# A change to a kernel

A Trainium2 kernel in raw Bass. Each change is traced through the code before it is run; then its result is given, and at the end why.

## The inputs

From the reference program:

~~~python
D_MODEL = 1024
BATCH = 1
SEQ = 512
DEPTH = 2
N_MIXERS = 2
N_HGRN_LAYERS = (DEPTH + 1) // 2
N_DSA_LAYERS = DEPTH // 2
HGRN_EXPAND = 128
HGRN_HEADS = D_MODEL // HGRN_EXPAND
HGRN_DK = HGRN_EXPAND
HGRN_DV = D_MODEL // HGRN_HEADS
HGRN_CHUNK = 32
ATT_HEADS = 16
ATT_HEAD_DIM = D_MODEL // ATT_HEADS
ATT_KV_HEADS = 2
ATT_GROUP = ATT_HEADS // ATT_KV_HEADS
IDX_HEADS = 8
IDX_HEAD_DIM = 64
TOPK_MAX = 256
Q_BLOCK = 128
DSA_SPLITS = (ATT_HEADS * ATT_HEAD_DIM, ATT_KV_HEADS * ATT_HEAD_DIM, ATT_KV_HEADS * ATT_HEAD_DIM,
              IDX_HEADS * IDX_HEAD_DIM, IDX_HEAD_DIM, IDX_HEADS)
DSA_IN_WIDTH = sum(DSA_SPLITS)
REL_BUCKETS = 32
REL_MAX_DIST = 128
D_FF = 2816
CONV_WIDTH = 3
EPS = 1e-6
NEG_BIG = -1e30
TINY = 1e-30
N_MIXERS_2 = 3
GRID_W = 64
N_HEADS = 16
HEAD_DIM = D_MODEL // N_HEADS
N_KV_HEADS = 4
ROPE_THETA = 10000.0
HY_ORDER = 2
HY_EMB_DIM = 33
HY_FILTER_WIDTH = 64
HY_FAST_DECAY = 0.3
HY_SLOW_DECAY = 1.5
HY_TARGET = 1e-2
S5_GROUP = 16
def setup_inputs(seed=0):
    out = dict(first_inputs(seed))
    for name, value in second_inputs(seed + 1).items():
        if name != "x":
            out[name + "_2"] = value
    return out
def setup_inputs(seed=0):
    import zlib
    import numpy as np
    out = dict(_drawn_inputs(seed))
    spreads = {}
    factors = {'rel_bias': 4.501,
     'ffn_conv_b': 3.834,
     'norm1_g_2': 4.652,
     'norm2_g_2': 6.547,
     'final_g_2': 2.957,
     'attn_q_gain_2': 8.0,
     'attn_k_gain_2': 8.0,
     'hy_conv_b_2': 4.749,
     'hy_f_b1_2': 4.105,
     'hy_f_b2_2': 3.017,
     'hy_f_freq_2': 8.0,
     'ffn_conv_b_2': 8.0}
    for name, (base, spread) in spreads.items():
        noise = np.random.default_rng([zlib.crc32(name.encode()), seed]).standard_normal(out[name].shape)
        drawn = base * np.exp(spread * noise) if base else spread * noise
        out[name] = __import__('jax').numpy.asarray(drawn.astype(out[name].dtype))
    for name, factor in factors.items():
        out[name] = (out[name] * factor).astype(out[name].dtype)
    return out
~~~

## The kernel

This version passes the check below. Parts that the changes do not touch are left out, as marked.

~~~python
import math
from contextlib import ExitStack
import numpy as np
import concourse.bass as bass
from concourse import mybir
F = mybir.dt.float32
R = mybir.dt.float32r
ALU = mybir.AluOpType
ACTF = mybir.ActivationFunctionType
AX_X = mybir.AxisListType.X
MUL, ADD, SUB = ALU.mult, ALU.add, ALU.subtract
L = 512
# ... lines 13 to 24 left out
GROUPS = ((0, 4), (4, 8), (8, 11))
# ... lines 26 to 39 left out
def shape_constants():
    f32 = np.float32
    c = {}
    c["ident"] = np.eye(128, dtype=f32)
    s, t = np.meshgrid(np.arange(128), np.arange(128), indexing="ij")
    masks = []
# ... lines 46 to 52 stand in the diff
    dist = np.maximum(511 - np.arange(640), 0)
    nf = np.maximum(dist, 16).astype(f32)
    large = 16 + (np.log(nf / f32(16)) / f32(math.log(8.0)) * f32(16)).astype(np.int32)
    bucket = np.where(dist < 16, dist, np.minimum(large, 31))
    c["onehot"] = (np.arange(32)[:, None] == bucket[None, :]).astype(f32)
    n_freq = 16
    inv = (f32(1.0) / (f32(10000.0) ** (np.arange(n_freq, dtype=f32) / f32(n_freq)))).astype(f32)
    pos = np.arange(L)
    ang = np.concatenate([(pos // 64).astype(f32)[:, None] * inv, (pos % 64).astype(f32)[:, None] * inv], axis=1)
# ... lines 62 to 90 left out
class Engine:
    def __init__(self, sem):
        self.sem, self.count, self.ops, self.seen = sem, 0, [], {}
    def wait(self, *marks):
        for m in marks:
            if m is None:
                continue
            if isinstance(m, list):
                self.wait(*m)
                continue
            sem, value = m
            if self.seen.get(sem, 0) < value:
                self.seen[sem] = value
                self.ops.append(lambda e, s=sem, v=value: e.wait_ge(s, v))
    def quiet(self, fn, *marks):
        self.wait(*marks)
        self.ops.append(fn)
    def run(self, fn, *marks):
        self.wait(*marks)
        self.count += 1
        self.ops.append(lambda e: fn(e).then_inc(self.sem, 1))
        return (self.sem, self.count)
    def dma(self, sem, total, out, in_, *marks):
        self.wait(*marks)
        self.ops.append(lambda e: e.dma_start(out, in_).then_inc(sem, 16))
# ... lines 116 to 118 left out
def stream_plan(A):
    items = []
    def cols(w, c0, n, k0=0, k1=None):
        v = w.rearrange("(k p) n -> p k n", p=128)
        return v[:, k0:(k1 if k1 is not None else v.shape[1]), c0:c0 + n]
    def w(name, *parts):
        placed, at = [], 0
        for p in parts:
            placed.append((p, at))
            at += p.shape[2]
        items.append(dict(kind="w", name=name, parts=placed, kt=parts[0].shape[1], n=at))
# ... lines 130 to 132 left out
    def ffn(up, down):
        for gi, (p0, p1) in enumerate(GROUPS):
            for p in range(p0, p1):
                w("gate", cols(up, 256 * p, 256))
                w("up", cols(up, DFF + 256 * p, 256))
                if gi and p == p0:
                    q0, q1 = GROUPS[gi - 1]
                    for j in range(4):
                        w("down", cols(down, 256 * j, 256, 2 * q0, 2 * q1))
        q0, q1 = GROUPS[-1]
        for j in range(4):
            w("down", cols(down, 256 * j, 256, 2 * q0, 2 * q1))
# ... lines 145 to 155 left out
    for n in SPLITS:
        o.append(o[-1] + n)
# ... lines 158 to 177 left out
    items.append(dict(kind="hold", name="hold"))
    for _ in range(3):
        items.append(dict(kind="rawhold", name="rawhold"))
# ... lines 181 to 183 left out
def build(nc, A, out, stop=99):
    ctx = ExitStack()
    with ctx:
        names = [0]
        def sb(shape, dt=F, stack=ctx):
            names[0] += 1
            return stack.enter_context(nc.sbuf_tensor(f"sb{names[0]}", list(shape), dt))
        def semaphore(name):
            return ctx.enter_context(nc.semaphore(name))
        PE, ACT, DVE, POOL, SP = (Engine(semaphore(f"s_{n}")) for n in ("pe", "act", "dve", "pool", "sp"))
        s_out = semaphore("s_out")
        ps = [ctx.enter_context(nc.psum_tensor(f"ps{b}", [128, 512], F)) for b in range(8)]
        pfree = [[] for _ in range(8)]
        x = sb([128, NT, L])
        hh, hl = sb([128, NT, L], R), sb([128, NT, L], R)
        raw = [sb([128, CW]) for _ in range(NRAW)]
        wh = [sb([128, CW], R) for _ in range(NW)]
        wl = [sb([128, CW], R) for _ in range(NW)]
        vec = sb([128, NVEC])
        ident, ones = sb([128, 128]), sb([128, 128])
        sq = [sb([128, L]) for _ in range(2)]
        rb = [sb([128, L]) for _ in range(2)]
# ... lines 206 to 212 stand in the diff
        def v(name, i=0, n=1):
            a, m = VEC[name]
            assert i + n <= m
            return vec[:, a + i:a + i + n]
        def load(dst, src, *marks, eng=None):
            s = semaphore(f"ld{names[0]}_{len(loads)}")
            loads.append(s)
            return (eng or SP).dma(s, 16, dst, src, *marks)
# ... lines 221 to 224 left out
        rfree = [[] for _ in range(NRAW)]
        rheld = [False] * NRAW
        wfree = [[] for _ in range(NW)]
# ... lines 228 to 237 left out
        at = dict(issue=0, split=0, take=0)
        def pump():
            while True:
                moved = False
                if at["issue"] < len(items):
                    it = items[at["issue"]]
                    r = it["r"]
                    if r is None:
# ... lines 246 to 257 left out
                if at["split"] < at["issue"]:
                    it = items[at["split"]]
                    if it["kind"] == "rawhold":
                        at["split"] += 1
                        moved = True
                    elif not wheld[it["w"]]:
                        s = it["w"]
                        wheld[s] = True
                        it["free"] = wfree[s]
                        if it["kind"] == "w":
# ... lines 268 to 271 left out
                            lo = POOL.run(lambda e, s=s, r=r, n=n: e.tensor_tensor(
# ... lines 273 to 276 left out
                        at["split"] += 1
# ... lines 278 to 280 left out
        def take(name):
            while True:
# ... lines 283 to 285 left out
                assert at["split"] >= at["take"], name
# ... lines 287 to 299 left out
        hfree = [[] for _ in range(NT)]
        def product(o, pairs, first, last, **kw):
            for i, ((ah, al), (bh, bl)) in enumerate(pairs):
                f, l = first and i == 0, last and i == len(pairs) - 1
                PE.quiet(lambda e, o=o, a=al, b=bh, f=f: e.matmul(o, a, b, start=f, stop=False, **kw))
                PE.quiet(lambda e, o=o, a=ah, b=bl: e.matmul(o, a, b, start=False, stop=False, **kw))
                m = lambda e, o=o, a=ah, b=bh, l=l: e.matmul(o, a, b, start=False, stop=l, **kw)
# ... lines 307 to 309 left out
        def project(it, banks, xh=None, xl=None, ready=None):
# ... lines 311 to 318 left out
            for k in range(it["kt"]):
                PE.wait(ready(k))
                for j, bk in enumerate(banks):
# ... lines 322 to 324 left out
                    marks.append(m)
# ... lines 326 to 337 left out
        def split(hi, lo, src, *marks, eng=None):
            a = ACT.run(lambda e: e.activation(hi, src, ACTF.Copy), *marks)
            b = (eng or DVE).run(lambda e: e.tensor_tensor(lo, src, hi.bitcast(F), SUB), a)
            return [a, b]
# ... lines 342 to 363 left out
        def inverse_rms(bank, n, done, heads=1):
# ... lines 365 to 371 left out
            m = DVE.run(lambda e: e.tensor_copy(wide, rc[i][:, 0:w].unsqueeze(2).broadcast_to([128, w, 128 // heads])), m, rbfree[i])
            return i, m
        def spread_rms(bank, im):
            i, m = im
            PE.wait(m, pfree[bank])
            for tt in range(4):
                f = mm(ps[bank][:, 128 * tt:128 * tt + 128], rb[i][:, 128 * tt:128 * tt + 128], ident[:, :], skip_group_check=True)
# ... lines 379 to 384 left out
        def normalise(gain, shift=None):
            r = spread_rms(STAT, inverse_rms(STAT, D, stat["m"]))
            for j in range(NT):
# ... lines 388 to 391 left out
                if shift is not None:
                    m = DVE.run(lambda e, j=j, t=t: e.tensor_scalar(t[:, :], t[:, :], shift(j), None, ADD), m)
                hready[j] = split(hh[:, j, :], hl[:, j, :], t[:, :], m, hfree[j])
                htfree[j % 2] = hready[j]
        def add_residual(it, scale=None, stats=True, **kw):
            for j0 in range(0, NT, 2):
# ... lines 398 to 404 left out
                for i in range(2):
                    j = j0 + i
                    b = banks[i]
                    if scale is None:
# ... lines 409 to 420 left out
        def fence():
            return [e.last() for e in (PE, ACT, DVE, POOL)] + stores
        m_x = None
        st = ExitStack()
        xt = sb([128, 4, D], stack=st)
        m_xt = [load(xt[:, t, :], A["x"][0].rearrange("(t p) d -> p t d", p=128)[:, t, :]) for t in range(4)]
        m_id = load(ident[:, :], A["c_ident"])
        pump()
        m_vec = load(vec[:, :], A["vec"], eng=ACT)
        m_ones = POOL.run(lambda e: e.memset(ones[:, :], 1.0))
        m_eps = POOL.run(lambda e: e.memset(eps[:, :], EPS))
# ... lines 432 to 435 left out
        for j in range(NT):
            b = j % 4
            PE.wait(pfree[b])
            for t in range(4):
                fn = lambda e, b=b, t=t, j=j: e.transpose(ps[b][:, 128 * t:128 * t + 128], xt[:, t, 128 * j:128 * j + 128], ident[:, :])
# ... lines 441 to 450 left out
        st = ExitStack()
        start = fence()
        oh, relb, bv = sb([32, 640], stack=st), sb([32, 16], stack=st), sb([16, 640], stack=st)
        m_oh = load(oh[:, :], A["c_onehot"], start, eng=ACT)
        m_rb = load(relb[:, :], A["rel_bias"], start, eng=ACT)
        m_bv = []
        for i in range(2):
            b = 4 + i
            m = PE.run(mm(ps[b][0:16, 0:320], relb[:, :], oh[:, 320 * i:320 * i + 320]), m_oh, m_rb, pfree[b])
            m_bv.append(DVE.run(lambda e, b=b, i=i: e.tensor_copy(bv[:, 320 * i:320 * i + 320], ps[b][0:16, 0:320]), m, start))
            pfree[b] = [m_bv[-1]]
        m_scratch = load(scratch.ap(), bv[:, :].unsqueeze(1).broadcast_to([16, 128, 640]), m_bv, eng=ACT)
        stores.append(m_scratch)
# ... lines 464 to 471 left out
        def hgrn():
            st = ExitStack()
            begin = [fence(), m_scratch]
            NE = 4
            I = sb([128, 4, D], stack=st)
            M = sb([128, 8, L], stack=st)
            E = [sb([128, L], stack=st) for _ in range(NE)]
# ... lines 479 to 485 stand in the diff
                it = take("i")
                for tt in range(4):
                    b = tt
                    PE.wait(pfree[b])
# ... lines 490 to 492 left out
                    m = ACT.run(lambda e, b=b, tt=tt, c=c: e.copy(I[:, tt, 256 * c:256 * c + 256], ps[b][:, 0:256]), m, *begin)
                    pfree[b] = [m]
                    i_ready.append(m)
                pump()
            sg_ready = []
            for c in range(4):
# ... lines 499 to 502 left out
                for i in range(2):
                    j, b = 2 * c + i, banks[i]
                    m = ACT.run(lambda e, j=j, b=b: e.activation(M[:, j, :], ps[b][:, :], ACTF.Sigmoid), done[i], *begin)
                    m = DVE.run(lambda e, j=j, b=b: e.tensor_tensor(M[:, j, :], M[:, j, :], ps[b][:, :], MUL), m)
                    pfree[b] = [m]
                    sg_ready.append(m)
# ... lines 509 to 512 left out
            efree = [[] for _ in range(NE)]
            qk_free, px_free, s_free, so_free = [[], []], [[], []], [[], []], []
            kw = dict(skip_group_check=True)
# ... lines 516 to 522 left out
            def head_inputs(h, done):
                i = h % 2
                f = ACT.run(lambda e: e.activation(P[i][:, :], ps[0][:, :], ACTF.Sigmoid), done[0], px_free[i], *begin)
                k = ACT.run(lambda e: e.activation(K[i][:, :], ps[0][:, :], ACTF.Sigmoid, scale=-1.0), qk_free[i])
                q = ACT.run(lambda e: e.copy(Q[i][:, :], ps[1][:, :]), done[1])
                pfree[0], pfree[1] = [k], [q]
                return dict(h=h, f=f, k=k, q=q)
            def prepare(g):
                h, i = g["h"], g["h"] % 2
                g["x"] = POOL.run(lambda e: e.memset(X[i][:, :], 1.0), px_free[i], *begin)
                a = DVE.run(lambda e: e.tensor_scalar(P[i][:, :], P[i][:, :], lbt[:, 3, h:h + 1], lbt[:, 2, h:h + 1], MUL, ADD), g["f"], m_lb)
                g["k"] = DVE.run(lambda e: e.tensor_scalar(K[i][:, :], K[i][:, :], lbt[:, 3, h:h + 1], None, MUL), g["k"])
                g["p"] = DVE.run(lambda e: e.tensor_scalar(P[i][:, :], P[i][:, :], TINY, None, ALU.max), a)
            def level(g, n):
# ... lines 537 to 539 left out
                Ev, Qv, Kv, Pv, Xv = (halves(t, n) for t in (E[s], Q[i], K[i], P[i], X[i]))
                a = DVE.run(lambda e: e.tensor_tensor(Ev[:, :, 1, :], Qv[:, :, 1, :], Pv[:, :, 1, :], MUL), g["q"], g["p"], efree[s])
                b = DVE.run(lambda e: e.tensor_tensor(Ev[:, :, 0, :], Kv[:, :, 0, :], Xv[:, :, 0, :], MUL), g["k"], g["x"])
                if n < 8:
                    bl, nb = 1 << n, 256 >> n
                    g["x"] = POOL.run(lambda e: e.tensor_tensor(
                        Xv[:, :, 0, :], Xv[:, :, 0, :], Pv[:, :, 1, bl - 1:bl].broadcast_to([128, nb, bl]), MUL), g["p"], b)
                    g["p"] = POOL.run(lambda e: e.tensor_tensor(
                        Pv[:, :, 1, :], Pv[:, :, 1, :], Pv[:, :, 0, bl - 1:bl].broadcast_to([128, nb, bl]), MUL), a, g["x"])
# ... lines 549 to 551 left out
            def level_scores(g, n, sm):
# ... lines 553 to 556 left out
                if n is None:
                    PE.wait(g["q"], g["k"])
                    a_, b_ = K[i], Q[i]
# ... lines 560 to 572 left out
                if n is None:
# ... lines 574 to 577 left out
            def collect(g, n, bk, p):
                i = g["h"] % 2
                if n == 8:
                    m = ACT.run(lambda e: e.copy(SO[:, 0:512], ps[bk][:, :]), p, so_free, *begin)
                    g["far"].append(m)
                elif n == 7:
# ... lines 584 to 591 stand in the diff
                        m = DVE.run(lambda e: e.tensor_tensor(o, src, mask, MUL), p, s_free[i], m_masks)
                    else:
                        m = DVE.run(lambda e: e.copy_predicated(o, mask.bitcast(mybir.dt.uint32), src), p, g["near"])
                    g["near"] = m
                pfree[bk] = [m]
# ... lines 597 to 623 left out
            def head_output(g):
# ... lines 625 to 630 left out
                m_ready.append(m)
# ... lines 632 to 637 left out
            for h in range(8):
# ... lines 639 to 647 left out
                for i, n in enumerate(ORDER):
                    if n is not None:
# ... lines 650 to 652 left out
                    queue.append((n, bk, p))
# ... lines 654 to 668 left out
            for j in range(NT):
                hready[j] = split(hh[:, j, :], hl[:, j, :], M[:, j, :], m_ready[j], last, eng=POOL if j % 2 else DVE)
            it = take("out")
            done = add_residual(it)
            for j in range(NT):
                hfree[j] = [done]
            st.close()
        ADA = [(l, j, half) for l in range(2) for j in range(24) for half in range(2)]
        NADA = 3
# ... lines 678 to 684 stand in the diff
                return
            ada_at["load"] += 1
            l, j, half = ADA[n]
            s = n % NADA
            view = A["ada_w_2"][l].rearrange("(k p) n -> p k n", p=128)[:, 4 * half:4 * half + 4, 256 * j:256 * j + 256]
            ada_land[n] = ACT.dma(s_ada[s], 16 * (n // NADA + 1), slots[s][:, :].rearrange("p (k n) -> p k n", n=256), view, ada_free[s])
        def ada_step(slots):
            n = ada_at["use"]
            if n == ada_at["load"]:
# ... lines 694 to 706 stand in the diff
            ada_last[0] = m
            ada_free[n % NADA] = [m]
            if half:
                ada_sum.append((l, j, m))
# ... lines 711 to 721 stand in the diff
                ada_done.append(m)
        ada_last, ada_sum = [None], []
        ada_done = []
        m_cact = ACT.run(lambda e: e.activation(cact[:, :], v("c", 0, 8), ACTF.Silu))
        def ffn(convs, offset, scale=None, spare=False):
# ... lines 727 to 733 stand in the diff
            if spare:
                ada_at["limit"] += len(ADA) // 2
                slots += [sb([128, 1024], stack=st) for _ in range(NADA)]
                for i in range(NADA):
                    ada_free[i] = [begin]
                    ada_load(slots)
            def conv(cv, tile, b, done, dst, *free):
                wt, bias = cv
                m = ACT.run(lambda e: e.activation(dst[:, :], ps[b][:, :], ACTF.Identity, bias=bias(tile), scale=wt(offset, tile)), done, *free)
                for tap in range(3):
                    sh = tap - offset
                    if sh < 0:
                        o, i = dst[:, -sh:L], ps[b][:, 0:L + sh]
                    elif sh > 0:
                        o, i = dst[:, 0:L - sh], ps[b][:, sh:L]
# ... lines 749 to 752 left out
            def up_pair(p):
# ... lines 754 to 756 left out
                g = []
                for i in range(2):
                    t = 2 * p + i
                    m = conv(convs[0], t, i, dg[i], yg[i], tfree[i])
# ... lines 761 to 766 stand in the diff
                for i in range(2):
                    t = 2 * p + i
                    b = 2 + i
# ... lines 770 to 781 stand in the diff
                q0, q1 = GROUPS[gi]
                t0 = 2 * q0
                rhs = dict(xh=lambda k: ah[:, (t0 + k) % ACT_RING, :], xl=lambda k: al[:, (t0 + k) % ACT_RING, :],
                           ready=lambda k: a_ready[t0 + k])
                it = take("down")
                done = add_residual(it, scale, stats=gi == len(GROUPS) - 1, rhs=rhs, banks=((4, 5), (4, 5)))
                for t in range(t0, 2 * q1):
                    a_free[t % ACT_RING] = [done]
            for gi, (p0, p1) in enumerate(GROUPS):
                for p in range(p0, p1):
                    up_pair(p)
# ... lines 793 to 800 stand in the diff
            for j in range(NT):
                hfree[j] = [last]
# ... lines 803 to 810 stand in the diff
                return v("cw0", 132 * layer + 44 * tap + tile)
            def bias(tile):
                return v("cb0", 44 * layer + tile)
            normalise(lambda j: v("ffn_norm", 8 * layer + j))
            ffn([(wt, bias), (lambda tap, tile: wt(tap, AF + tile), lambda tile: bias(AF + tile))], 2, spare=True)
# ... lines 816 to 827 left out
        def attend(units, logits, soften, value, o_of, finish, pool):
            P, PT, mx, nm, sm, rs = pool
            pf, ptf = [[] for _ in P], [[] for _ in PT]
            LB, TB = (0, 1, 2), (3, 4)
            info = {}
            def first(u):
# ... lines 834 to 841 left out
                n = POOL.run(lambda e_: e_.tensor_scalar(P[k][:, 0:S], P[k][:, 0:S], rs[:, c], 1.0, MUL, MUL), r, e)
                info[u] = n
            def second(u):
                k, S, b = u % len(P), units[u][2], TB[u % 2]
                PE.wait(pfree[b], info[u])
                for s in range(S // 128):
                    f = lambda e, s=s: e.transpose(ps[b][:, 128 * s:128 * s + 128], P[k][:, 128 * s:128 * s + 128], ident[:, :])
# ... lines 849 to 876 left out
        def softmax_pool(st):
            return ([sb([128, L], stack=st) for _ in range(3)], [sb([128, L], stack=st) for _ in range(2)],
                    *(sb([128, 8], stack=st) for _ in range(4)))
        OBANK = (5, 6)
        def finish_heads(u, unit, m):
            h, tt, S = unit
            if h % 2 == 1 and tt == 3:
                j, b = h // 2, OBANK[(h // 2) % 2]
                hi = ACT.run(lambda e: e.activation(hh[:, j, :], ps[b][:, :], ACTF.Copy), m, hfree[j])
                lo = DVE.run(lambda e: e.tensor_tensor(hl[:, j, :], ps[b][:, :], hh[:, j, :].bitcast(F), SUB), hi)
# ... lines 887 to 894 left out
        def dsa():
            st = ExitStack()
            begin = fence()
# ... lines 898 to 904 left out
            relu = [sb([128, L], stack=st) for _ in range(2)]
            T = [sb([128, L], stack=st) for _ in range(4)]
            Lg = [sb([128, L], stack=st) for _ in range(2)]
# ... lines 908 to 910 left out
            m_c = [load(cmin[:, :], A["c_cmin"], begin), load(cadd[:, :], A["c_cadd"], begin)]
            sel = [work[:, 128 * (tt * (tt + 1) // 2):128 * (tt * (tt + 1) // 2) + 128 * (tt + 1)] for tt in range(4)]
            Tsem = [semaphore(f"s_T{i}") for i in range(4)]
            Tfree = [[] for _ in range(4)]
            Tland = {}
            def load_bias(h):
                s = h % 4
                src = bass.AP(tensor=scratch, offset=128 * 640 * h + 127, ap=[[639, 128], [1, 512]])
                Tland[h] = ACT.dma(Tsem[s], 16 * (h // 4 + 1), T[s][:, :], src, Tfree[s], begin, m_scratch)
# ... lines 920 to 922 left out
            for c in range(2):
# ... lines 924 to 927 left out
                for i in range(2):
                    j, b = 2 * c + i, banks[i]
                    m = ACT.run(lambda e, j=j, b=b: e.copy(qi[:, j, :], ps[b][:, :]), done[i], begin)
                    pfree[b] = [m]
                    qi_ready.append(m)
# ... lines 933 to 935 left out
            m_ki = ACT.run(lambda e: e.copy(ki[:, :], ps[4][:, :]), done[0], begin)
# ... lines 937 to 941 left out
            m_wi = DVE.run(lambda e: e.tensor_scalar(wi[:, :, :].rearrange("p a b -> p (a b)"), ps[5][:, 0:32],
                                                     float(8 ** -0.5 * 64 ** -0.5), None, MUL), m, begin)
# ... lines 944 to 948 left out
            for tt in range(1, 4):
                S = 128 * (tt + 1)
                for h in range(8):
                    b = (4, 5, 6)[n % 3]
                    pr = slice(64 * (h % 2), 64 * (h % 2) + 64)
                    m = PE.run(mm(ps[b][:, 0:S], qi[pr, h // 2, 128 * tt:128 * tt + 128], ki[pr, 0:S]), qi_ready, m_ki, pfree[b])
                    s = n % 2
                    m = ACT.run(lambda e, b=b, s=s, S=S: e.activation(relu[s][:, 0:S], ps[b][:, 0:S], ACTF.Relu), m, rl[s], begin)
# ... lines 957 to 967 left out
            m_sel = [DVE.run(lambda e: e.tensor_copy(sel[0], cadd[:, :]), m_c, begin)]
            m8m = None
            for tt in range(1, 4):
# ... lines 971 to 973 left out
                for _ in range(TOPK // 8):
# ... lines 975 to 977 left out
                m_sel.append(m)
# ... lines 979 to 982 left out
            for i in range(2):
                m_k.append(ACT.run(lambda e, i=i: e.copy(k2[:, i, :], ps[i][:, :]), done[i], begin))
# ... lines 985 to 991 left out
            m_v = ACT.run(lambda e: e.copy(V[:, :, :].rearrange("p a b -> p (a b)"), ps[2][:, :]), m, begin)
# ... lines 993 to 995 left out
            for c in range(4):
# ... lines 997 to 1000 left out
                for i in range(2):
                    j, b = 2 * c + i, banks[i]
                    m = ACT.run(lambda e, j=j, b=b: e.copy(q[:, j, :], ps[b][:, :]), done[i], begin)
                    pfree[b] = [m]
                    m_q.append(m)
# ... lines 1006 to 1010 left out
            def logits(unit, b):
                h, tt, S = unit
                pr = slice(64 * (h % 2), 64 * (h % 2) + 64)
                return PE.run(mm(ps[b][:, 0:S], q[pr, h // 2, 128 * tt:128 * tt + 128], k2[pr, h // 8, 0:S]), m_q[h // 2], m_k)
            def soften(unit, b, m, P, mx, nm, sm, free):
# ... lines 1016 to 1028 left out
                a = ACT.run(lambda e: e.activation(P[:, 0:S], lg, ACTF.Exp, bias=nm, scale=1.0, accum_out=sm), m2, free)
# ... lines 1030 to 1042 left out
        def attention(scale):
            st = ExitStack()
            begin = fence()
# ... lines 1046 to 1050 left out
            qg = [sb([128, L], stack=st) for _ in range(2)]
            t2 = [sb([128, L], stack=st) for _ in range(2)]
            pool = softmax_pool(st)
            m_c = [load(d[:, :], A[n], begin) for d, n in ((cos, "c_cos"), (sin, "c_sin"), (perm, "c_perm"), (pairs, "c_pairs"))]
            gf, tf = [[], []], [[], []]
            n = [0]
            def rotate(dst, b, done, gain):
# ... lines 1058 to 1060 left out
                a = ACT.run(lambda e: e.activation(qg[i][:, :], ps[b][:, :], ACTF.Copy, scale=gain), done, gf[i], begin)
# ... lines 1062 to 1068 left out
                m = DVE.run(lambda e: e.tensor_tensor(t2[i][:, :], ps[B2][:, :], sin[:, :], MUL), p2, tf[i], m_c, begin)
# ... lines 1070 to 1074 left out
                m = DVE.run(lambda e: e.tensor_tensor(dst, t2[i][:, :], ps[B1][:, :], MUL), m, r, begin)
# ... lines 1076 to 1079 left out
            for g in range(2):
# ... lines 1081 to 1084 left out
                for i in range(2):
                    m_k.append(rotate(kr[:, 2 * g + i, :], banks[i], done[i], v("k_gain")))
# ... lines 1087 to 1089 left out
            for tt in range(4):
# ... lines 1091 to 1093 left out
                m_v.append(ACT.run(lambda e, b=b, tt=tt: e.copy(V[:, tt, :], ps[b][:, 0:256]), m, begin))
# ... lines 1095 to 1098 left out
            for c in range(4):
# ... lines 1100 to 1103 left out
                for i in range(2):
                    m_q.append(rotate(q[:, 2 * c + i, :], banks[i], done[i], v("q_gain")))
# ... lines 1106 to 1108 left out
            def logits(unit, b):
                h, tt, S = unit
                pr = slice(64 * (h % 2), 64 * (h % 2) + 64)
                return PE.run(mm(ps[b][:, :], q[pr, h // 2, 128 * tt:128 * tt + 128], kr[pr, h // 4, :]), m_q[h // 2], m_k)
            def soften(unit, b, m, P, mx, nm, sm, free):
                m = DVE.run(lambda e: e.tensor_reduce(mx, ps[b][:, :], AX_X, ALU.max), m)
                m = DVE.run(lambda e: e.tensor_scalar(nm, mx, -0.125, None, MUL), m)
                a = ACT.run(lambda e: e.activation(P[:, :], ps[b][:, :], ACTF.Exp, bias=nm, scale=0.125, accum_out=sm), m, free)
# ... lines 1117 to 1128 left out
        def hyena(scale):
            st = ExitStack()
            begin = fence()
            u = sb([128, 24, L], stack=st)
            aT = sb([64, L], stack=st)
            w1, w2 = sb([33, 64], stack=st), sb([64, 64], stack=st)
# ... lines 1135 to 1141 stand in the diff
            u_ready = []
            for c in range(12):
                it = take("hy")
                banks = ((0, 1), (2, 3))[c % 2]
                done = project(it, banks)
                release(it, done[-1])
                for i in range(2):
                    t, b = 2 * c + i, banks[i]
                    m = ACT.run(lambda e, t=t, b=b: e.activation(u[:, t, :], ps[b][:, :], ACTF.Identity, bias=v("hy_cb", t),
                                                                 scale=v("hy_cw", 24 + t)), done[i], begin)
# ... lines 1152 to 1156 left out
                    u_ready.append(m)
                pump()
            all_h = done[-1]
            zt = sf[0:33, 0:L]
            m_z = load(zt, A["c_zT"], begin)
# ... lines 1162 to 1165 left out
            def sine(dst, b, bias, m):
                t, k = df[0:64, 0:L], df[0:64, L:2 * L]
                m = DVE.run(lambda e: e.tensor_scalar(t, ps[b][0:64, :], bias, v("freq")[0:64], ADD, MUL), m, begin)
# ... lines 1169 to 1174 left out
                return ACT.run(lambda e: e.activation(dst, t, ACTF.Sin), n, begin)
# ... lines 1176 to 1180 left out
            held = [take("rawhold") for _ in range(3)]
# ... lines 1182 to 1186 left out
            POOL.wait(*[h["raw_free"] for h in held])
            ACT.wait(hold["free"])
            POOL.wait(hold["free"])
            Fb = raw[held[0]["r"]][:, :].rearrange("p (t c) -> p t c", t=4)
            KK = raw[held[1]["r"]][:, :].rearrange("p (f q c) -> p f q c", f=2, q=4)
            XX = raw[held[2]["r"]][:, 0:1024].rearrange("p (q c) -> p q c", q=4)
            A4 = raw[held[2]["r"]][:, 1024:2048].rearrange("p (q c) -> p q c", q=4)
            hv, lv = (t[:, 0:6, :].rearrange("p a l -> p (a l)").rearrange("p (w t c) -> p w t c", w=3, t=4) for t in (hh, hl))
            Yv = Yt[:, :].rearrange("p (w f c) -> p w f c", w=2, f=2)
# ... lines 1196 to 1202 stand in the diff
            def filters(o, cq):
                nld[0] += 2
                nld[1] += 1
                src = A["hy_f_w3_2"][0]
                for d_ in range(2):
                    c = 2048 * o + 1024 * d_ + 256 * cq
                    mw = ACT.dma(s_w3, 16 * nld[0], w3[:, 256 * d_:256 * d_ + 256], src[:, c:c + 256], free["w3"], begin)
                md = ACT.dma(s_dec, 16 * nld[1], dec[:, :, :], A["c_decay"][:, :, 256 * cq:256 * cq + 256], free["dec"], begin)
                ev = []
                for lt in range(4):
                    b = lt % 2
                    PE.wait(mw, m_a, pfree[b])
                    p = PE.run(mm(ps[b][:, :], aT[:, 128 * lt:128 * lt + 128], w3[:, :]))
                    m = None
                    for d_ in range(2):
                        m = DVE.run(lambda e, b=b, lt=lt, d_=d_: e.tensor_tensor(
                            Fb[:, lt, 256 * d_:256 * d_ + 256], ps[b][:, 256 * d_:256 * d_ + 256], dec[:, lt, :], MUL), p, md, free["Fb"])
                    pfree[b] = [m]
                    ev.append(m)
                free["w3"], free["dec"] = [p], [m]
                z0 = DVE.run(lambda e: e.memset(Fb[0:1, 0, 256:512], 0.0), ev)
                a = DVE.run(lambda e: e.tensor_tensor(sv, Fb[:, :, 0:256], Fb[:, :, 256:512], ADD), z0, free["s"])
                b_ = POOL.run(lambda e: e.tensor_tensor(dv, Fb[:, :, 0:256], Fb[:, :, 256:512], SUB), z0, free["d"])
                s_r = split(hv[:, 0], lv[:, 0], sv, a, free["sh"], eng=POOL)
# ... lines 1227 to 1233 stand in the diff
                        c = 256 * d_ + 128 * ct
                        f = mm(ps[2][:, ct:ct + 1], Fb[:, lt, c:c + 128], ones[:, 0:1], i == 0, i == 7)
                        if ct == 1 and i == 7:
                            p = PE.run(f)
                        else:
                            PE.quiet(f)
                free["Fb"] = [p]
                c = 2 * (cnt[0] % 4)
                cnt[0] += 1
# ... lines 1243 to 1249 stand in the diff
                for half, b in ((0, bA), (1, bB)):
                    PE.wait(pfree[b])
                    for q, sc in ((half, srcs[0]), (2 + half, srcs[1])):
                        cols = slice(256 * q + 128 * ft, 256 * q + 128 * ft + 128)
                        o = ps[b][:, 0:256] if q < 2 else ps[b][:, 256:512]
                        m = product(o, [((fwh[:, kt, cols], fwl[:, kt, cols]), (hv[:, sc, 2 * half + kt, :], lv[:, sc, 2 * half + kt, :]))
                                        for kt in range(2)], True, True)
                    out_marks.append(m)
                i = ft
                a = ACT.run(lambda e: e.copy(ef[i][:, :], ps[bA][:, :]), out_marks[0], efree[i])
                pfree[bA] = [a]
                m = DVE.run(lambda e: e.tensor_tensor(dst[:, 0:2, :].rearrange("p a c -> p (a c)"), ef[i][:, :], ps[bB][:, :], ADD),
                            a, out_marks[1], dfree)
                m2 = DVE.run(lambda e: e.tensor_tensor(dst[:, 2, :], ef[i][:, 0:256], ps[bB][:, 0:256], SUB), a)
                m3 = DVE.run(lambda e: e.tensor_tensor(dst[:, 3, :], ps[bB][:, 256:512], ef[i][:, 256:512], SUB))
# ... lines 1265 to 1277 stand in the diff
                    b = 2 + half
                    PE.wait(pfree[b])
                    for t in range(2):
                        for ct in range(2):
                            j = 2 * cq + ct
                            src = u[:, j, half + 256 * t:256 * t + 256:2]
                            o = ps[b][:, 256 * t + 128 * ct:256 * t + 128 * ct + 128]
                            f = lambda e, o=o, src=src: e.transpose(o, src, ident[:, :])
# ... lines 1286 to 1289 left out
                                PE.quiet(f)
                    o = slice(2 * half, 2 * half + 2)
                    src = ps[b][:, :].rearrange("p (t c) -> p t c", t=2)
                    a = split(hv[:, 2, o, :], lv[:, 2, o, :], src, p, free["zh"])
# ... lines 1294 to 1300 stand in the diff
                    Kv = KK[:, ft].rearrange("p (f w) c -> p f w c", w=2)
                    Xv = XX.rearrange("p (f w) c -> p f w c", w=2)
                    Av = A4.rearrange("p (f w) c -> p f w c", w=2)
                    a, b = [], []
# ... lines 1305 to 1311 stand in the diff
                    free["XX"] = [s_]
                    UV = A4.rearrange("p (k w) c -> p k w c", w=2)
                    x1 = POOL.run(lambda e: e.tensor_tensor(UV[:, 0], Yv[:, :, 0, :], Yv[:, :, 1, :], ADD), c_, s_)
                    x2 = POOL.run(lambda e: e.tensor_tensor(UV[:, 1], Yv[:, :, 0, :], Yv[:, :, 1, :], SUB))
                    free["Yt"] = [x2]
# ... lines 1317 to 1324 stand in the diff
                for ct in range(2):
                    b = 6 + ct
                    j = 2 * cq + ct
                    PE.wait(pfree[b])
                    for half, (qc, qs) in enumerate(((0, 3), (2, 1))):
                        pairs = []
                        for ft in range(2):
                            for q, g in ((qc, half), (qs, 2 + half)):
                                cs = slice(128 * ct, 128 * ct + 128)
                                pairs.append(((yh[:, ft, q, cs], yl[:, ft, q, cs]),
                                              (ivh[:, ft, 256 * g:256 * g + 256], ivl[:, ft, 256 * g:256 * g + 256])))
                        p = product(ps[b][:, 256 * half:256 * half + 256], pairs, True, True)
                    t = tv[ct]
                    a = ACT.run(lambda e, j=j, t=t: e.activation(t[:, :], u[:, j, :], ACTF.Copy, scale=v("skip", 8 * o + j)),
                                u_ready[j], tfree[ct])
                    tw = t[:, :].rearrange("p (t two) -> p two t", two=2)
                    m = DVE.run(lambda e, b=b, ct=ct, tw=tw: e.scalar_tensor_tensor(
                        tw, ps[b][:, :].rearrange("p (two t) -> p two t", two=2), fl["inv"][:, ct:ct + 1], tw, MUL, ADD),
                        a, p, fl["minv"])
                    pfree[b] = [m]
                    u_ready[j] = DVE.run(lambda e, j=j, t=t: e.tensor_tensor(u[:, j, :], t[:, :], u[:, 8 * (o + 1) + j, :], MUL),
                                         m, u_ready[8 * (o + 1) + j])
                    tfree[ct] = [u_ready[j]]
                free["y"] = [p]
                return p
# ... lines 1350 to 1365 stand in the diff
                    zr[i + 1] = tokens(todo[i + 1][1])
            last = invert(*todo[n - 1], fl[n - 1], yr[n - 1])
            sqfree[0], sqfree[1] = efree
            htfree[0], htfree[1] = tfree
# ... lines 1370 to 1375 left out
            for j in range(NT):
                hready[j] = split(hh[:, j, :], hl[:, j, :], u[:, j, :], u_ready[j], last, free["zh"], free["sh"],
                                  eng=POOL if j % 2 else DVE)
# ... lines 1379 to 1407 left out
        begin = fence()
        st = ExitStack()
        ot = sb([128, 4, D], stack=st)
        for tt in range(4):
            stored = []
            for half in range(2):
                b = (2 * tt + half) % 4
                PE.wait(pfree[b])
                for i in range(4):
                    j = 4 * half + i
                    f = lambda e, b=b, i=i, j=j, tt=tt: e.transpose(ps[b][:, 128 * i:128 * i + 128], x[:, j, 128 * tt:128 * tt + 128], ident[:, :])
# ... lines 1419 to 1423 left out
                eng = DVE if half else ACT
                o = ot[:, tt, 512 * half:512 * half + 512]
                fn = (lambda e, o=o, b=b: e.tensor_copy(o, ps[b][:, :])) if half else (lambda e, o=o, b=b: e.copy(o, ps[b][:, :]))
                m = eng.run(fn, m, begin)
                pfree[b] = [m]
                stored.append(m)
# ... lines 1430 to 1434 left out
        def _(e):
# ... lines 1436 to 1438 left out
        def _(e):
# ... lines 1440 to 1442 left out
        def _(e):
# ... lines 1444 to 1446 left out
        def _(e):
            for op in POOL.ops:
                op(e)
        @block.tensor
        def _(e):
# ... lines 1452 to 1488 left out
~~~

## The check

Each version is built for the chip and then run in the instruction-level simulator with its race detector on. The run must end, and the outputs must be finite and agree with the reference within bounds. A version can fail by a data race, a semaphore race, a deadlock, NaN or inf, wrong values, a read of memory that it has not written, or a refusal by the build. The simulator fills memory that was never written with NaN and refuses most reads of bytes that still belong to an earlier tile. The race detector takes semaphore waits and drains, with what follows from them, as order. Queue order serves between TensorE's matmuls and transposes, except in the row-tile case below; on another engine it does not order a compute instruction's write after an earlier compute instruction's read, whatever the distance. It also counts as data races, when nothing orders them, two engines on one PSUM bank and 32-partition quadrant, reads included; two matmuls from different row tiles of one tiling mode into one bank and quadrant; and two Pool instructions in which different Q7 cores both read or both write the same 16 partitions, the cores being counted from each operand's start partition. A wait on an engine's compute instruction covers its earlier compute instructions. Most reads of SBUF or PSUM bytes last written under another tensor's name are refused, padding included.

## Change 1, to the kernel above

~~~diff
--- before.py
+++ after.py
@@ -46,7 +46,6 @@
     for n in range(7):
         b = 1 << n
         masks.append((s // (2 * b) == t // (2 * b)) & ((s // b) % 2 == 0) & ((t // b) % 2 == 1))
-    masks.append(s == t)
     c["masks"] = np.concatenate(masks, axis=1).astype(f32)
     c["cmin"] = np.where(t <= s, f32(3e38), f32(NEG)).astype(f32)
     c["cadd"] = np.where(t <= s, f32(0), f32(NEG)).astype(f32)
@@ -206,7 +205,8 @@
         rc = [sb([128, 8]) for _ in range(2)]
         ht = [sb([128, L]) for _ in range(2)]
         eps = sb([128, 1])
-        acc = [sb([128, 256]) for _ in range(2)]
+        acc4 = sb([128, 1024])
+        acc = [acc4[:, 256 * i:256 * i + 256] for i in range(4)]
         mod = sb([128, 96])
         cact = sb([128, 8])
         g1c = sb([128, 8])
@@ -479,7 +479,7 @@
             Q, K, P, X = ([sb([128, L], stack=st) for _ in range(2)] for _ in range(4))
             S = [sb([128, L], stack=st) for _ in range(2)]
             SO = sb([128, 768], stack=st)
-            masks = sb([128, 1024], stack=st)
+            masks = sb([128, 896], stack=st)
             m_masks = load(masks[:, :], A["c_masks"], *begin)
             i_ready = []
             for c in range(4):
@@ -584,8 +584,7 @@
                     m = ACT.run(lambda e: e.copy(SO[:, 512:768], ps[bk][:, 0:256]), p, so_free, *begin)
                     g["far"].append(m)
                 else:
-                    c = 7 if n is None else n
-                    mask = masks[:, 128 * c:128 * c + 128].unsqueeze(1).broadcast_to([128, 4, 128])
+                    mask = (ident[:, :] if n is None else masks[:, 128 * n:128 * n + 128]).unsqueeze(1).broadcast_to([128, 4, 128])
                     o = S[i][:, :].rearrange("p (t q) -> p t q", t=4)
                     src = ps[bk][:, :].rearrange("p (t q) -> p t q", t=4)
                     if n == 0:
@@ -678,7 +677,7 @@
         s_ada = [semaphore(f"s_ada{i}") for i in range(NADA)]
         ada_at = dict(load=0, use=0, limit=0)
         ada_land, ada_free = {}, [[] for _ in range(NADA)]
-        accfree = [[], []]
+        accfree = [[] for _ in acc]
         def ada_load(slots):
             n = ada_at["load"]
             if n == ada_at["limit"] or n - ada_at["use"] >= NADA:
@@ -694,13 +693,13 @@
                 return
             ada_at["use"] += 1
             l, j, half = ADA[n]
-            a = acc[j % 2]
+            a = acc[j % 4]
             w = slots[n % NADA][:, :].rearrange("p (k n) -> p k n", n=256)
             m = None
             for i in range(4):
                 k = 4 * half + i
                 if k == 0:
-                    m = DVE.run(lambda e: e.tensor_scalar(a[:, :], w[:, 0, :], cact[:, 0:1], None, MUL), ada_land[n], accfree[j % 2], m_cact)
+                    m = DVE.run(lambda e: e.tensor_scalar(a[:, :], w[:, 0, :], cact[:, 0:1], None, MUL), ada_land[n], accfree[j % 4], m_cact)
                 else:
                     m = DVE.run(lambda e, k=k, i=i: e.scalar_tensor_tensor(a[:, :], w[:, i, :], cact[:, k:k + 1], a[:, :], MUL, ADD),
                                 ada_land[n], m or ada_last[0])
@@ -711,11 +710,11 @@
         def ada_finish():
             while ada_sum:
                 l, j, m = ada_sum.pop(0)
-                a = acc[j % 2]
+                a = acc[j % 4]
                 PE.wait(pfree[6], m)
                 PE.quiet(mm(ps[6][:, 0:1], a[:, 0:128], ones[:, 0:1]))
                 p = PE.run(mm(ps[6][:, 1:2], a[:, 128:256], ones[:, 0:1]))
-                accfree[j % 2] = [p]
+                accfree[j % 4] = [p]
                 c = 48 * l + 2 * j
                 m = DVE.run(lambda e, c=c: e.tensor_tensor(mod[:, c:c + 2], ps[6][:, 0:2], v("ada_b", c, 2), ADD), p)
                 pfree[6] = [m]
@@ -727,7 +726,7 @@
             st = ExitStack()
             begin = fence()
             ah, al = sb([128, ACT_RING, L], R, st), sb([128, ACT_RING, L], R, st)
-            yg, yu, sg, pr = ([sb([128, L], stack=st) for _ in range(2)] for _ in range(4))
+            yg, yu, sg = ([sb([128, L], stack=st) for _ in range(2)] for _ in range(3))
             a_ready, a_free = {}, [[] for _ in range(ACT_RING)]
             tfree = [[begin], [begin]]
             slots = []
@@ -761,6 +760,8 @@
                     pfree[i] = [m]
                     g.append(ACT.run(lambda e, i=i: e.activation(sg[i][:, :], yg[i][:, :], ACTF.Silu), m, tfree[i]))
                 pump()
+                if spare:
+                    ada_finish()
                 it = take("up")
                 du = project(it, (2, 3))
                 release(it, du[-1])
@@ -770,12 +771,12 @@
                     if convs[1] is not None:
                         m = conv(convs[1], t, b, du[i], yu[i], tfree[i])
                         pfree[b] = [m]
-                        m = DVE.run(lambda e, i=i: e.tensor_tensor(pr[i][:, :], sg[i][:, :], yu[i][:, :], MUL), m, g[i], tfree[i])
+                        m = DVE.run(lambda e, i=i: e.tensor_tensor(yu[i][:, :], sg[i][:, :], yu[i][:, :], MUL), m, g[i], tfree[i])
                     else:
-                        m = DVE.run(lambda e, i=i, b=b: e.tensor_tensor(pr[i][:, :], sg[i][:, :], ps[b][:, :], MUL), du[i], g[i], tfree[i])
+                        m = DVE.run(lambda e, i=i, b=b: e.tensor_tensor(yu[i][:, :], sg[i][:, :], ps[b][:, :], MUL), du[i], g[i], tfree[i])
                         pfree[b] = [m]
                     s = t % ACT_RING
-                    a_ready[t] = split(ah[:, s, :], al[:, s, :], pr[i][:, :], m, a_free[s], begin, eng=POOL)
+                    a_ready[t] = split(ah[:, s, :], al[:, s, :], yu[i][:, :], m, a_free[s], begin, eng=POOL)
                     tfree[i] = [m] + a_ready[t]
                 pump()
             def down(gi):
@@ -793,8 +794,6 @@
                     for _ in range(5 if spare else 0):
                         ada_step(slots)
                         ada_load(slots)
-                        if len(ada_sum) == 2:
-                            ada_finish()
                     if gi and p == p0:
                         down(gi - 1)
             last = PE.last()
@@ -803,8 +802,9 @@
             if spare:
                 while ada_at["use"] < ada_at["load"]:
                     ada_step(slots)
+            down(len(GROUPS) - 1)
+            if spare:
                 ada_finish()
-            down(len(GROUPS) - 1)
             st.close()
         def ffn1(layer):
             def wt(tap, tile):
@@ -1135,7 +1135,7 @@
             w3 = sb([64, 512], stack=st)
             dec = sb([128, 4, 256], stack=st)
             sf, df = sb([128, 1024], stack=st), sb([128, 1024], stack=st)
-            Yt = sb([128, 1024], stack=st)
+            Yt = acc4
             inv = sb([128, 8], stack=st)
             m_w1 = load(w1[:, :], A["hy_f_w1_2"][0], begin)
             m_w2 = load(w2[:, :], A["hy_f_w2_2"][0], begin)
@@ -1196,7 +1196,7 @@
             sv, dv = (t[:, :].rearrange("p (t c) -> p t c", t=4) for t in (sf, df))
             ef, tv = [sq[0], sq[1]], [ht[0], ht[1]]
             efree, tfree = [sqfree[0], sqfree[1]], [htfree[0], htfree[1]]
-            free = dict(w3=[], dec=[], Fb=[], s=[], d=[], sh=[all_h], dh=[all_h], zh=[all_h], KK=[], XX=[], A4=[], Yt=[], y=[])
+            free = dict(w3=[], dec=[], Fb=[], s=[], d=[], sh=[all_h], dh=[all_h], zh=[all_h], KK=[[], []], XX=[], A4=[], Yt=[begin], y=[])
             nld = [0, 0]
             s_w3, s_dec = semaphore("s_w3"), semaphore("s_dec")
             cnt = [0]
@@ -1227,7 +1227,9 @@
                 d_r = split(hv[:, 1], lv[:, 1], dv, b_, free["dh"], eng=POOL)
                 free["s"], free["d"] = s_r, d_r
                 ab = ACT.run(lambda e: e.activation(Fb[:, :, :], Fb[:, :, :], ACTF.Abs), a, b_)
-                PE.wait(ab, pfree[2])
+                return dict(s=s_r, d=d_r, ab=ab, K={})
+            def filter_norm(fl):
+                PE.wait(fl["ab"], pfree[2])
                 for ct in range(2):
                     for i in range(8):
                         lt, d_ = i // 2, i % 2
@@ -1243,7 +1245,7 @@
                 m = DVE.run(lambda e: e.reciprocal(inv[:, c:c + 2], ps[2][:, 0:2]), p)
                 pfree[2] = [m]
                 m = DVE.run(lambda e: e.tensor_scalar(inv[:, c:c + 2], inv[:, c:c + 2], 2.0 ** -9, None, MUL), m)
-                return dict(s=s_r, d=d_r, inv=inv[:, c:c + 2], minv=m)
+                fl["inv"], fl["minv"] = inv[:, c:c + 2], m
             def transform(srcs, ready, ft, dst, dfree, bA, bB):
                 PE.wait(fw_it["ready"], *ready)
                 out_marks = []
@@ -1265,13 +1267,11 @@
                 pfree[bB] = [m3]
                 efree[i] = [m3]
                 return m3, out_marks[1]
-            def filter_transform(fl):
-                r = []
-                for ft in range(2):
-                    m, p = transform((0, 1), (fl["s"], fl["d"]), ft, KK[:, ft], free["KK"], 0, 1)
-                    r.append(m)
-                free["sh"], free["dh"] = [p], [p]
-                fl["K"] = r
+            def filter_transform(fl, ft):
+                m, p = transform((0, 1), (fl["s"], fl["d"]), ft, KK[:, ft], free["KK"][ft], 0, 1)
+                fl["K"][ft] = m
+                if ft:
+                    free["sh"], free["dh"] = [p], [p]
             def tokens(cq):
                 ready = []
                 for half in range(2):
@@ -1294,7 +1294,7 @@
                     pfree[b] = a
                     ready += a
                 return ready
-            def convolve(o, cq, fl, z):
+            def convolve(o, cq, fl, z, between):
                 yr = []
                 for ft in range(2):
                     m, p = transform((2, 2), (z,), ft, XX, free["XX"], 4, 5)
@@ -1305,7 +1305,7 @@
                     for f_ in range(2):
                         kc = Kv[:, f_, 0:1, :].broadcast_to([128, 2, 256])
                         ks = Kv[:, f_, 1:2, :].broadcast_to([128, 2, 256])
-                        a.append(DVE.run(lambda e, f_=f_, kc=kc: e.tensor_tensor(Av[:, f_], Xv[:, f_], kc, MUL), m, fl["K"], free["A4"]))
+                        a.append(DVE.run(lambda e, f_=f_, kc=kc: e.tensor_tensor(Av[:, f_], Xv[:, f_], kc, MUL), m, fl["K"][ft], free["A4"]))
                         b.append(DVE.run(lambda e, f_=f_, ks=ks: e.tensor_tensor(Xv[:, f_], Xv[:, f_], ks, MUL), a))
                     c_ = DVE.run(lambda e: e.tensor_tensor(Yv[:, 0], Av[:, :, 0, :], Xv[:, :, 1, :], SUB), a, b, free["Yt"])
                     s_ = DVE.run(lambda e: e.tensor_tensor(Yv[:, 1], Av[:, :, 1, :], Xv[:, :, 0, :], ADD), a, b)
@@ -1317,8 +1317,9 @@
                     r = split(yh[:, ft], yl[:, ft], A4, x1, x2, free["y"], eng=POOL)
                     free["A4"] = r
                     yr += r
+                    free["KK"][ft] = [b[-1]]
+                    between(ft)
                 free["zh"] = [p]
-                free["KK"] = [b[-1]]
                 return yr
             def invert(o, cq, fl, yr):
                 PE.wait(iv_it["ready"], yr)
@@ -1350,16 +1351,20 @@
             todo = [(o, cq) for o in range(2) for cq in range(4)]
             n = len(todo)
             fl, zr, yr = {}, {}, {}
+            def ahead(i):
+                return lambda ft: filter_transform(fl[i], ft) if i < n else None
             fl[0] = filters(*todo[0])
-            filter_transform(fl[0])
+            for ft in range(2):
+                ahead(0)(ft)
+            filter_norm(fl[0])
             fl[1] = filters(*todo[1])
             zr[0] = tokens(todo[0][1])
             for i in range(n):
                 if i:
                     invert(*todo[i - 1], fl[i - 1], yr[i - 1])
-                yr[i] = convolve(*todo[i], fl[i], zr[i])
+                yr[i] = convolve(*todo[i], fl[i], zr[i], ahead(i + 1))
                 if i + 1 < n:
-                    filter_transform(fl[i + 1])
+                    filter_norm(fl[i + 1])
                 if i + 2 < n:
                     fl[i + 2] = filters(*todo[i + 2])
                 if i + 1 < n:
~~~

### Trace

1. Hunks in order.
   - `shape_constants`: the eighth mask (`s == t`) goes; `c["masks"]` falls from 1024 to 896 columns.
   - Persistent buffers: two `acc` tensors of 256 columns become one `acc4` of 1024 columns with four views.
   - `hgrn`: the `masks` tile has 896 columns; the diagonal case reads `ident`.
   - `accfree` gets four lists; `ada_step` and `ada_finish` index by `j % 4` (bank 6).
   - `ffn`: `pr` goes and the product lands in `yu`. `ada_finish` moves from after the steps into `up_pair`, with one more call after the last `down`.
   - `hyena`: `Yt = acc4`, with `free["Yt"]=[begin]`. `free["KK"]` becomes one list per `ft`.
   - `hyena`: `filters` splits into `filters` and `filter_norm` (bank 2, `inv`). `filter_transform` runs per `ft` (banks 0, 1) through `between` inside `convolve`.

2. Masks. The loop `for n in range(7)` gives 7 × 128 = 896 columns, and the tile has 896. The highest slice is n = 6, columns 768 to 895, because n = 7 and n = 8 take the ACT copy branches. For `n is None` the view is `ident`, [128,128] fp32, broadcast to [128,4,128], with the same values as the old mask. The bitcast sees 1.0 as nonzero. Is the `ident` load ordered before the DVE read? `copy_predicated` waits on `p`, a PE mark. PE's transposes read `ident` long before, and those had to follow its load. The wait that those transposes take is in an omitted line, but they read the same bytes from the same load. Closed.

3. Space. Persistent growth is 4096 − 2048 = 2048 bytes.
   - `hyena` before: u 49152, aT 2048, w1 and w2 512, w3 2048, dec 4096, sf and df 8192, Yt 4096, inv 32, in all 70176 bytes above the old base. After, it is 66080 + 2048 = 68128.
   - `hgrn` after: I 16384, M 16384, E 8192, Q/K/P/X 16384, S 4096, SO 3072, masks 3584, in all 68096. With the 2048 this is 70144 above the old base, 32 bytes below what hyena already used. Any tile allocated in omitted `hgrn` lines is not counted.
   - `ffn` loses 4096 and gains 2048.
   - `attention` is clearly smaller in its printed tiles. `dsa` has omitted allocations, so its total cannot be formed. That remains a residual uncertainty, with no printed failure.

4. `acc` rotation. `ADA` runs (j, half) in order, with five steps per pair p.
   - Pair 0 runs n = 0..4: j = 0 and 1 complete, j = 2 is half done in slot 2. `up_pair(1)` then calls `ada_finish`, which reads slots 0 and 1 and sets `accfree[0]` and `accfree[1]`.
   - Pair 1 runs n = 5..9: j = 2, 3, 4 complete in slots 2, 3, 0. j = 4 starts at n = 8 and waits on `accfree[0]`, the PE mark for j = 0.
   - Pair 2 runs n = 10..14: j = 5 and 6 complete, j = 7 is half done; slots 1, 2, 3. `up_pair(2)` had emptied j = 2, 3 and 4.
   - A batch touches at most three j, and all completed earlier ones are drained first. Can a fifth j overwrite a pending one? No, the drain precedes each batch.
   - Last: the limit is 48 and pair 9 runs n = 45..47. `up_pair(10)` drains them, so the late `ada_finish` finds nothing left.
   - The second layer starts at j = 0, and 24 % 4 = 0 keeps the rotation.

5. Bank 6. `ada_finish` waits `pfree[6], m` before its matmuls and sets `pfree[6] = [m]` from the DVE read. Gate and up use banks 0 to 3, down uses 4 and 5. The two matmuls write columns 0 and 1. A second start flag clears bits and not data, as the Trainium skill's page "PSUM — Partial Sum Buffer" states, and neither column accumulates afterwards. The PE wait names a DVE mark already emitted, so no cycle arises.

6. In-place `yu`. In the conv branch, DVE reads `sg` and `yu` and writes `yu`, waiting on `m`, the mark that `conv` returns. Input and output are the same elements, so no shifted overlap exists. ACT in `split` waits for the product; POOL reads `yu` after waiting on ACT. The next overwrite, `conv(..., yu[i], tfree[i])` or the direct product, waits on `tfree[i] = [m] + a_ready[t]`, which holds both readers. With `convs[1]` None, `yu` is otherwise unused. Closed by that `tfree` line.

7. `Yt = acc4`. Could the first `Yv` write overtake PE's last read of `acc`? `c_` waits `free["Yt"]`, which holds `fence()`, with PE, ACT, DVE and POOL last marks. `s_` follows with waits on `a, b`, behind the wait already in the DVE queue. Later rounds wait on `x2`, a POOL mark that covers x1. The bytes read are written by `c_` and `s_` under `acc4`'s own name. The ADA work belongs to the spare `ffn1` calls and its limit is used up after two of them.

8. The split filters. Trips for n = 8:
   - Prologue: filters 0, transform 0 (ft 0, 1), norm 0, filters 1, tokens 0.
   - i = 0: `convolve` 0 with `between` transforming filter 1, norm 1, filters 2.
   - i = 3: invert 2, convolve 3 with transform 4, norm 4, filters 5.
   - i = 7: `ahead(8)` does nothing, as `i < n` is false, and no norm follows.

   Does `filters(i+2)` overwrite `Fb` before norm i+1 reads it? Its DVE writes wait `free["Fb"] = [p]`, set by norm i+1 just before. Does it overwrite `hv[:,0]` or `hv[:,1]` before both transforms read them? `free["sh"]` takes the PE mark of ft = 1, which also covers ft = 0. `invert(i-1)` reads `fl["inv"]`, set by norm i−1 in trip i−2 or the prologue; the four `inv` pairs rotate in order.

   For reuse of an `inv` pair, norm i+4 writes in trip i+3 and invert i reads in trip i+1. A later invert's PE wait on `pfree[6]` or `pfree[7]` takes that DVE mark and precedes the norm's PE `p`, on which the DVE write waits.

9. `KK` per half. Inside `convolve` at ft = 0, the reads of `KK[:,0]` are `a` and `b`. `free["KK"][0] = [b[-1]]` is set before `between(0)`. In the transform, the DVE write `m` takes `dfree`, an explicit wait on `b[-1]`. `m2` and `m3` follow behind that wait. Is it enough for the `a` reads? Each `b` waits on `a`, and a mark covers earlier DVE instructions. The next `convolve` waits `fl["K"][ft]`, the `m3` of that ft, covering m and m2. Half 1 is untouched until its own readers finish.

10. Scratch and banks in the interleave. Both transforms of one ft use `ef[ft]`. The second ACT copy waits `efree[i] = [m3]` of the first, which closes the reuse. Banks 4 and 5 serve z, banks 0 and 1 the filter. `filters` also uses 0 and 1 and waits on `pfree[b]`. Bank 2 is shared by norm and `tokens`: norm waits `pfree[2]`, and `tokens` waits on the reciprocal's mark. `p` in `convolve` is local, so `free["zh"] = [p]` still names the z transform. All waits point to marks already issued, so no deadlock forms.

11. Weighing. No printed line shows a fault. The riskiest new access is the overwrite of `KK[:, ft]` in the middle of `convolve`, closed by `free["KK"][ft] = [b[-1]]` placed before `between(ft)`. The fence on `acc4` closes the other new sharing. The remaining doubt is space in `dsa`, whose total cannot be formed. The forecast is a pass.

Verdict before the run: it passes the check (chance of passing: 86 in 100).

### Result

The version passed the check.

## Why change 1 passed

A near version was refused by the build:

~~~text
AssertionError: ran out of SBUF while allocating tensor sb67 (dt.float32[128, 1024]); need 4096B, have 2976B (base=226368, top=229344)
  line 1401, in <lambda>: lambda: ffn1(0),
  line 814, in ffn1: ffn([(wt, bias), (lambda tap, tile: wt(tap, AF + tile), lambda tile: bias(AF + tile))], 2, spare=True)
  line 734, in ffn: slots += [sb([128, 1024], stack=st) for _ in range(NADA)]
  line 189, in sb: return stack.enter_context(nc.sbuf_tensor(f"sb{names[0]}", list(shape), dt))
~~~

From that version to this one (the hunks that bear on the fault; one other is left out):

~~~diff
--- before.py
+++ after.py
@@ -206,5 +206,6 @@
         ht = [sb([128, L]) for _ in range(2)]
         eps = sb([128, 1])
-        acc = [sb([128, 256]) for _ in range(4)]
+        acc4 = sb([128, 1024])
+        acc = [acc4[:, 256 * i:256 * i + 256] for i in range(4)]
         mod = sb([128, 96])
         cact = sb([128, 8])
@@ -726,5 +727,5 @@
             begin = fence()
             ah, al = sb([128, ACT_RING, L], R, st), sb([128, ACT_RING, L], R, st)
-            yg, yu, sg, pr = ([sb([128, L], stack=st) for _ in range(2)] for _ in range(4))
+            yg, yu, sg = ([sb([128, L], stack=st) for _ in range(2)] for _ in range(3))
             a_ready, a_free = {}, [[] for _ in range(ACT_RING)]
             tfree = [[begin], [begin]]
@@ -771,10 +772,10 @@
                         m = conv(convs[1], t, b, du[i], yu[i], tfree[i])
                         pfree[b] = [m]
-                        m = DVE.run(lambda e, i=i: e.tensor_tensor(pr[i][:, :], sg[i][:, :], yu[i][:, :], MUL), m, g[i], tfree[i])
+                        m = DVE.run(lambda e, i=i: e.tensor_tensor(yu[i][:, :], sg[i][:, :], yu[i][:, :], MUL), m, g[i], tfree[i])
                     else:
-                        m = DVE.run(lambda e, i=i, b=b: e.tensor_tensor(pr[i][:, :], sg[i][:, :], ps[b][:, :], MUL), du[i], g[i], tfree[i])
+                        m = DVE.run(lambda e, i=i, b=b: e.tensor_tensor(yu[i][:, :], sg[i][:, :], ps[b][:, :], MUL), du[i], g[i], tfree[i])
                         pfree[b] = [m]
                     s = t % ACT_RING
-                    a_ready[t] = split(ah[:, s, :], al[:, s, :], pr[i][:, :], m, a_free[s], begin, eng=POOL)
+                    a_ready[t] = split(ah[:, s, :], al[:, s, :], yu[i][:, :], m, a_free[s], begin, eng=POOL)
                     tfree[i] = [m] + a_ready[t]
                 pump()
@@ -1135,5 +1136,5 @@
             dec = sb([128, 4, 256], stack=st)
             sf, df = sb([128, 1024], stack=st), sb([128, 1024], stack=st)
-            Yt = sb([128, 1024], stack=st)
+            Yt = acc4
             inv = sb([128, 8], stack=st)
             m_w1 = load(w1[:, :], A["hy_f_w1_2"][0], begin)
@@ -1196,5 +1197,5 @@
             ef, tv = [sq[0], sq[1]], [ht[0], ht[1]]
             efree, tfree = [sqfree[0], sqfree[1]], [htfree[0], htfree[1]]
-            free = dict(w3=[], dec=[], Fb=[], s=[], d=[], sh=[all_h], dh=[all_h], zh=[all_h], KK=[[], []], XX=[], A4=[], Yt=[], y=[])
+            free = dict(w3=[], dec=[], Fb=[], s=[], d=[], sh=[all_h], dh=[all_h], zh=[all_h], KK=[[], []], XX=[], A4=[], Yt=[begin], y=[])
             nld = [0, 0]
             s_w3, s_dec = semaphore("s_w3"), semaphore("s_dec")
~~~

SBUF space in `ffn` with `spare=True` is where the near version ran out. Going from two to four `acc` buffers adds 4 × 1024 − 2 × 1024 = 2048 bytes per partition that stay live throughout. The near version kept `pr` (2 × 2048 bytes) and was refused at `slots += [sb([128, 1024], stack=st) for _ in range(NADA)]`: 4096 bytes needed, 2976 left, 1120 short.

The passing version allocates `yg, yu, sg` only, which frees 4096 bytes. The same allocation then has 7072 bytes and leaves 2976. It must be the last of the three slots, since 7072 would not hold two more. `acc4` itself takes the same 4096 bytes as four separate tensors, so dropping `pr` is what clears this message.

Reusing `yu` stays correct because `tfree[i] = [m] + a_ready[t]` makes the next writer wait for both readers in `split`.

`Yt = acc4` saves another 4096 bytes in `hyena`, with `Yt=[begin]` ordering its first write behind the fence. Whether `hyena` would have fitted without it is not run, as the build stopped earlier, in `ffn1(0)`. The deciding rule, that live tensors must fit below the allocator's top, comes from the message.

On a chip. No chip run of this version is shown, and a pass in the simulator leaves that open.

The trace in hindsight. The forecast was right. Step 3 decided the near version's risk with "`ffn` loses 4096 and gains 2048", a net 2048 bytes less than the kernel that already fitted. It did not see how thin the margin was: the message implies 928 bytes free in `ffn` with `spare=True` in the kernel before the change. Steps 6 and 7 close the two reuses that pay for the space.

Its `hyena` sums (70176 and 68128) and `hgrn` sum (70144) recount correctly.

Step 2 leaned on an omitted wait for the `ident` load, step 3 on omitted `hgrn` lines and unprinted `dsa` tiles, step 7 on the unprinted order of the `ffn1` calls. The pass settles the space doubt for every phase. Step 11 ranked `KK` as riskiest; the near run failed on space instead.

To carry over. When a change enlarges buffers that live for the whole kernel, compare growth and savings in each scoped phase separately, and for each buffer merged to pay for it, check that the next writer waits for every reader.
